# A change to a kernel

A Trainium2 kernel in raw Bass. Each change is traced through the code before it is run; then its result is given, and at the end why.

## The inputs

From the reference program:

~~~python
D_MODEL = 1024
BATCH = 1
SEQ = 256
DEPTH = 2
GRID_W = 64
CTX_LEN = 256
N_MIXERS = 2
N_HEADS = 16
N_KV_HEADS = 4
HEAD_DIM = D_MODEL // N_HEADS
GROUP = N_HEADS // N_KV_HEADS
Q_DIM = N_HEADS * HEAD_DIM
KV_DIM = N_KV_HEADS * HEAD_DIM
WINDOW = 128
BLOCK = 128
ROPE_THETA = 10000.0
ROPE_QUARTER = HEAD_DIM // 4
CONV_WIDTH = 3
D_FF = 2816
N_MOD = 9
RMS_EPS = 1e-6
NEG_INF = -1e30
HALF_STEP = 0.5
DEPTH_2 = 1
HEAD_DIM_2 = 64
ROPE_DIM = HEAD_DIM_2 // 4
ROPE_THETA_2 = 500000.0
NORM_EPS = 1e-6
ATTN_SCALE = HEAD_DIM_2 ** -0.5
NSA_HEADS = 8
NSA_GROUPS = 2
NSA_REP = NSA_HEADS // NSA_GROUPS
CMP_LEN = 32
CMP_STRIDE = 16
CMP_HIDDEN = 256
SEL_BLOCK = 64
SEL_TOPN = 8
WINDOW_2 = 512
WIN_QBLOCK = 128
NSA_QCHUNK = 64
MOBA_HEADS = 8
MOBA_BLOCK = 256
MOBA_TOPK = 3
MOBA_QCHUNK = 16
PAD_MULT = 256
D_FF_2 = ((-(-8 * D_MODEL // 3)) + 255) // 256 * 256
PLE_DIM = 256
IN_COLS = sum(IN_SPLITS)
IN_CUTS = tuple(int(c) for c in np.cumsum(IN_SPLITS)[:-1])
def setup_inputs(seed=0):
    out = dict(first_inputs(seed))
    for name, value in second_inputs(seed + 1).items():
        if name != "x":
            out[name + "_2"] = value
    return out
def setup_inputs(seed=0):
    import zlib
    import numpy as np
    out = dict(_drawn_inputs(seed))
    spreads = {}
    factors = {'attn_sink': 8.0,
     'nsa_q_gain_2': 7.18,
     'nsa_kc_gain_2': 8.0,
     'nsa_ks_gain_2': 8.0,
     'nsa_kw_gain_2': 8.0,
     'nsa_pe_k_2': 8.0,
     'nsa_pe_v_2': 3.951,
     'moba_q_gain_2': 7.178,
     'moba_k_gain_2': 8.0,
     'g_ple_2': 3.98}
    for name, (base, spread) in spreads.items():
        noise = np.random.default_rng([zlib.crc32(name.encode()), seed]).standard_normal(out[name].shape)
        drawn = base * np.exp(spread * noise) if base else spread * noise
        out[name] = __import__('jax').numpy.asarray(drawn.astype(out[name].dtype))
    for name, factor in factors.items():
        out[name] = (out[name] * factor).astype(out[name].dtype)
    return out
~~~

## The kernel

This version passes the check below. Parts that the changes do not touch are left out, as marked.

~~~python
from collections import namedtuple
from contextlib import ExitStack
import concourse.bass as bass
from concourse import mybir
F32 = mybir.dt.float32
F32R = mybir.dt.float32r
I32 = mybir.dt.int32
ALU = mybir.AluOpType
ACT = mybir.ActivationFunctionType
P = 128
D = 1024
NC = D // P
S = 256
T2 = 2 * S
D_FF = 2816
FFN_HALVES = (10, 12)
HID = max(FFN_HALVES)
assert sum(FFN_HALVES) * P == D_FF
N_MOD = 9
# ... lines 20 to 26 left out
PI_SAFE = 3.1415925
PARTS = ((0, 0), (0, 1), (1, 0))
N_FIRST = 2 * NC
N_MODS = 2 * N_MOD * NC
NT = 14
# ... lines 32 to 38 stand in the diff
    def phase(name, ul, elems, src=None, at=0, cols=COLS[X]):
        first[name] = len(units)
        for n in ul:
            units.append(Unit(name, n, src or name, at + n, elems, cols))
    def ffn(f, gu, dn):
        n0, n1 = FFN_HALVES
        if f < 3:
            k = APART[f]
            phase(f"gu{f}ax", range(k), UNIT, gu)
            phase(f"gu{f}az", range(k), UNIT, gu, cols=COLS[Z])
            phase(f"gu{f}a", range(k, n0), UNIT, gu, cols=BOTH)
            phase(f"dn{f}a", range(NC), n0 * P, dn + "a", cols=BOTH)
            phase(f"gu{f}b", range(n1), UNIT, gu, n0, BOTH)
            phase(f"dn{f}bx", range(NC), n1 * P, dn + "b")
            phase(f"dn{f}bz", range(NC), n1 * P, dn + "b", cols=COLS[Z])
        else:
            phase(f"gu{f}a", range(n0), UNIT, gu)
            phase(f"dn{f}a", range(NC), n0 * P, dn + "a")
            phase(f"gu{f}b", range(n1), UNIT, gu, n0)
            phase(f"dn{f}b", range(NC), n1 * P, dn + "b")
# ... lines 59 to 66 left out
    phase("attn_kvx", range(2), UNIT, "attn_kv")
    phase("attn_q", range(NC // 2), UNIT)
    phase("attn_kvz", range(2), UNIT, "attn_kv", cols=COLS[Z])
    phase("attn_o", range(NC // 2), UNIT)
    ffn(3, "gu11", "dn11")
    phase("w_in_a", range(8), UNIT)
    phase("w_in_b", range(2), UNIT)
    phase("w_in_c", range(2), UNIT)
    phase("w_in_d", range(8), UNIT)
    phase("w_up", range(4), UNIT)
    phase("w_out", range(4), UNIT)
    ffn(4, "gu2", "dn2")
    phase("ple_gate", range(4), UNIT)
    phase("ple_proj", range(1), UNIT)
    return units, first
UNITS, FIRST = weight_units()
COUNT = {name: sum(u.phase == name for u in UNITS) for name in FIRST}
def phase_units(*names):
    return [u for name in names for u in range(FIRST[name], FIRST[name] + COUNT[name])]
def numbered(units, start=0):
# ... lines 87 to 93 stand in the diff
assert made == N_MODS
def mods_by(u):
    return sum(len(g) for v, g in MOD_OF.items() if v < u)
GU = [f"gu{f}{h}" for f in range(5) for h in "ab"] + [f"gu{f}a{s}" for f in range(3) for s in "xz"]
GATED = numbered(sorted(phase_units("conv_cux", "conv_cuz", *GU)))
HALVED = numbered(sorted(phase_units("conv_b", *GU)))
CONV = numbered(phase_units("conv_cux", "conv_cuz"))
def halves_by(tile, *names):
    return max(HALVED[u] + 1 for u in phase_units(*[n for n in names if n in FIRST]) if UNITS[u].ul == tile)
def sum_out(o):
    return 2 * o + 1
def sum_in(i):
    return 2 * i if i < 7 else i + 6
def build(nc, t, out, vec_at):
    pe, dve, act, sp, pool = nc.tensor, nc.vector, nc.scalar, nc.sync, nc.gpsimd
# ... lines 109 to 111 left out
    def sem(name):
        return nc.alloc_semaphore(name)
# ... lines 114 to 126 left out
    tok = sb("tok", [P, 9])
    stats = sb("stats", [P, 5, 64])
    y = sb("y", [P, NC, T2])
    mod_raw = [sb(f"mod_raw{j}", [P, D]) for j in range(2)]
    mod_sb = sb("mod_sb", [P, N_MODS, 2])
    cond = sb("cond", [P, NC, 2])
    ab = sb("ab", [P, 2, NC, 2])
    ps_g = mem.enter_context(nc.psum_tensor("ps_g", [P, 4, 512], F32))
    ps_s = mem.enter_context(nc.psum_tensor("ps_s", [P, 4, 512], F32))
# ... lines 136 to 139 left out
    h1 = [sb(f"h{j}", [P, NC, T2], F32R, b1) for j in range(2)]
    wide = sb("wide", [P, 2, 2, S + 2], F32, b1)
    cond_b = sb("cond_b", [P, 2, D], F32, b1)
    early1 = ExitStack()
    w_scale = [y[:].rearrange("p a (b n) -> p (a b) n", n=P).rearrange("p (m k) n -> p m k n", m=4),
               sb("w_scale", [P, 4, NC, P], F32, early1)[:]]
    w_shift = sb("w_shift", [P, NC, D], F32, early1)
# ... lines 147 to 153 left out
    hid1 = [sb(f"hid{j}", [P, HID, T2], F32R, b1) for j in range(2)]
# ... lines 155 to 177 left out
    b_mod = vecs[:, vec_at["b_mod"]:vec_at["b_mod"] + 2 * N_MODS].rearrange("p (m s) -> p m s", s=2)
    dump = ps_s[:, 2:4, :].rearrange("p a n -> p (a n)")
# ... lines 180 to 198 left out
    def mod_at(layer, k):
        a = (layer * N_MOD + k) * NC
        return mod_sb[:, a:a + NC, :]
    def g_at(layer, n):
        a = vec_at["norm_g"] + (layer * 6 + n) * 2 * NC
        return vecs[:, a:a + 2 * NC].rearrange("p (c s) -> p c s", s=2)
    def compress_w(kv, jp):
        if kv == 1:
            return yt[:, jp, :]
        if jp < 8:
            return x[:, jp, S:T2]
        return mod_raw[(jp - 8) // 4][:, S * (jp % 4):S * (jp % 4) + S]
    IN = [(0, 0, 0), (0, 3, 2), (0, 6, 4), (1, 0, 0), (1, 3, 2), (1, 6, 4)]
    IN2 = {6: "g_mix", 7: "g_ffn", 8: "g_ple"}
    OUT = [(0, 2, 1, 0.5), (0, 5, 3, 1.0), (0, 8, 5, 0.5), (1, 2, 1, 0.5), (1, 5, 3, 1.0), (1, 8, 5, 0.5)]
    def stream_of(u):
        return Z if UNITS[u].cols == COLS[Z] else X
    def slot(p, s):
        return pair_slots[p % 2][:, :, COLS[s]]
# ... lines 218 to 224 stand in the diff
        "outz": ("v01", "23", "Vab", "cd", ""),
        "kvq": ("v", "01", "23", "V", "ab", "cd", ""),
    }
    Item = namedtuple("Item", "q k n mask sink neg_sink weight v tile half qt first last open close")
    items1, items2 = [], []
    for tile in range(NC):
        for half in range(2):
            head = (tile // 4) * 8 + half * 4 + tile % 4
            kvh = head // 4
            for qt in range(2):
                rws = slice(half * HD, (half + 1) * HD)
                items1.append(Item(
                    q1[rws, tile, qt * P:(qt + 1) * P], k1[rws, kvh // 2, :], T2, band[:, qt, :],
# ... lines 238 to 240 left out
    for tile in range(4):
        for half in range(2):
            head = half * 4 + tile
            rws = slice(half * HD, (half + 1) * HD)
            for qt in range(2):
# ... lines 246 to 251 left out
                for b, (kt_, vc_) in enumerate(((12, 0), (13, P))):
# ... lines 253 to 255 left out
    for j in range(4):
        for half in range(2):
            rws = slice(half * HD, (half + 1) * HD)
# ... lines 259 to 267 left out
        for it in items:
            closed.append(n)
            n += it.close
        return Attention(items, hid, b, kept, closed)
    att1 = attention_plan(items1, hid1, 0, 0)
# ... lines 273 to 279 stand in the diff
    cond_in = sem("cond_in")
    scale_in = [sem(f"scale_in{j}") for j in range(2)]
    shift_in = [sem(f"shift_in{j}") for j in range(NC)]
    raw_in = [sem(f"raw_in{j}") for j in range(2)]
    mod_in = [sem(f"mod_in{j}") for j in range(2)]
    hi_made, lo_made = sem("hi_made"), sem("lo_made")
# ... lines 286 to 292 stand in the diff
        [sem(f"{n}_{s}") for s in "xz"]
        for n in ("sq_made", "sq_added", "sums_done", "var_made", "std_made", "rstd_made", "spread"))
    ab_made = sem("ab_made")
    n_mult, n_shift, n_high, n_low, o_scaled, o_mult, o_added = (
        [sem(f"{n}_{s}") for s in "xz"]
        for n in ("n_mult", "n_shift", "n_high", "n_low", "o_scaled", "o_mult", "o_added"))
    conv_mid = sem("conv_mid")
    conv_step = sem("conv_step")
    pads_made = sem("pads_made")
    rot_turned, rot_made, rot_step = sem("rot_turned"), sem("rot_made"), sem("rot_step")
    neg_made = sem("neg_made")
    i_scores, i_top, i_max, i_exp, i_total, i_sum, i_normed, i_turned, i_copied, i_out, i_half, i_kept, i_sink = (
        sem(n) for n in ("i_scores", "i_top", "i_max", "i_exp", "i_total", "i_sum", "i_normed", "i_turned", "i_copied",
                         "i_out", "i_half", "i_kept", "i_sink"))
    gn_hi, gn_lo = sem("gn_hi"), sem("gn_lo")
    flat_made = sem("flat_made")
    angle_step, sines_made = sem("angle_step"), sem("sines_made")
    br_logits, br_sig, br_turned, br_copied, br_made = (
        sem(n) for n in ("br_logits", "br_sig", "br_turned", "br_copied", "br_made"))
    r_square, r_summed, r_var, r_std, r_rows, r_spread, r_normed = (
        sem(n) for n in ("r_square", "r_summed", "r_var", "r_std", "r_rows", "r_spread", "r_normed"))
    r_swapped, r_cos, r_sin, r_rotated = (sem(n) for n in ("r_swapped", "r_cos", "r_sin", "r_rotated"))
    c_first, c_hidden, c_turned, c_hid_c, c_second = (
        sem(n) for n in ("c_first", "c_hidden", "c_turned", "c_hid_c", "c_second"))
    kc_copied, vc_copied, kc_squared, kc_summed, kc_var, kc_std, kc_step, kc_swapped, kc_made = (
        sem(n) for n in ("kc_copied", "vc_copied", "kc_squared", "kc_summed", "kc_var", "kc_std", "kc_step",
                         "kc_swapped", "kc_made"))
    merge_a, merge_sum, merge_hi, merge_lo = (sem(n) for n in ("merge_a", "merge_sum", "merge_hi", "merge_lo"))
    p_hi, p_lo = sem("p_hi"), sem("p_lo")
    pair_done, pair_mult, pair_added = sem("pair_done"), sem("pair_mult"), sem("pair_added")
    def sync_program():
        for dst, src in ((vecs[:], t["vecs"]), (mats[:], t["mats"]), (swap2[:], t["swap2"])):
            sp.dma_start(dst, src).then_inc(consts_in, 16)
        sp.dma_start(cond_b[:], t["cond"].partition_broadcast(P)).then_inc(cond_in, 16)
# ... lines 327 to 342 stand in the diff
                sp.dma_start(mod_raw[g % 2][:], t["w_mod"][g]).then_inc(mod_in[g % 2], 16)
        for pair in range(NC // 2):
            two = slice(2 * pair, 2 * pair + 2)
            sp.wait_ge(pair_added, pair + 1)
            sp.dma_start(out[:, two, :], x[:, two, 0:S]).then_inc(stored, 16)
# ... lines 348 to 354 stand in the diff
                for k in range(NC):
                    mm = pe.matmul(ps_g[0:2, n, :], cond[:, k, :], w_scale[n][:, :, k, :],
                                   start=(k == 0), stop=(k == NC - 1))
                mm.then_inc(by_pe, 1)
                pe.wait_ge(copied_by_pe, n + 1)
                for m in range(4):
# ... lines 361 to 367 stand in the diff
                    mm = pe.matmul(ps_s[:, s, S + j:S + j + 1], pair_of(ssum, s)[:, a, j * P:(j + 1) * P],
                                   ones[:, 0:1], start=(a == 0), stop=(a == 1))
            mm.then_inc(sums_done[s], 1)
        def spread_out(r, s):
            pe.wait_ge(rstd_made[s], r + 1)
            for j in range(2):
                mm = pe.matmul(ps_s[:, s, j * P:(j + 1) * P],
                               tok[:, 4 * s + 2 + j:4 * s + 3 + j].to_broadcast([P, P]), ident, start=True, stop=True)
            mm.then_inc(spread[s], 1)
        def rstd(r, s):
            sums(r, s)
            spread_out(r, s)
        def normed(i, s):
            return lambda k: pe.wait_ge(n_low[s], 4 * i + k // 2 + 1)
        def feature_unit(u, acts, kc, mt, ready=None, beside=None):
            w = [w_[u % 2][:, 0:kc * mt * P].rearrange("p (k n) -> p k n", k=kc) for w_ in (w_hi, w_lo)]
            cs = UNITS[u].cols
# ... lines 385 to 399 left out
        def token_unit(u, acts, beside=None):
# ... lines 401 to 403 left out
            for i in range(UNITS[u].cols.start // P, UNITS[u].cols.stop // P):
                for k in range(NC):
                    if beside is not None:
                        beside(i * NC + k)
                    for n, (wp, ap) in enumerate(PARTS):
                        mm = pe.matmul(ps_g[:, 2 * (u % 2) + i // 2, S * (i % 2):S * (i % 2) + S],
                                       acts[ap][:, k, i * P:(i + 1) * P], w[wp][:, k, :],
                                       start=(k == 0 and n == 0), stop=(k == NC - 1 and n == 2))
                    if k == NC // 2 - 1 and (i + 1) * P == UNITS[u].cols.stop:
                        mm.then_inc(half_done, 1)
            mm.then_inc(unit_done, 1)
        def feature_phase(name, acts, kc, mt, ready=None, beside=None):
            for n, u in enumerate(phase_units(name)):
                feature_unit(u, acts, kc, mt, ready if n == 0 else None,
                             None if beside is None else lambda at, n=n: beside(n, at))
        def norms_at(s, o, sums_o, spread_o, i, sums_i, spread_i):
            def beside(n, at):
                if (n, at) == sums_o:
                    sums(sum_out(o), s)
                if (n, at) == spread_o:
                    spread_out(sum_out(o), s)
                if (n, at) == sums_i:
                    sums(sum_in(i), s)
                if (n, at) == spread_i:
                    spread_out(sum_in(i), s)
            return beside
# ... lines 430 to 436 stand in the diff
                              norms_at(Z, i - 1, (0, 12), (1, 0), i, (4, 6), (4, 14)))
                feature_phase(f"gu{f}az", h, NC, 2, normed(i, Z))
            feature_phase(f"gu{f}a", h, NC, 2, normed(i, X) if f >= 3 else None)
            feature_phase(f"dn{f}a", hid, n0, 1, lambda k: pe.wait_ge(
                half_lo, halves_by(k, f"gu{f}a", f"gu{f}ax", f"gu{f}az")))
            feature_phase(f"gu{f}b", h, NC, 2)
            by_tile = lambda k: pe.wait_ge(half_lo, halves_by(k, f"gu{f}b"))
            if f < 3:
                o = (0, 2, 3)[f]
                feature_phase(f"dn{f}bx", hid, n1, 1, by_tile)
                feature_phase(f"dn{f}bz", hid, n1, 1, None,
                              norms_at(X, o, (1, 1), (1, 9), o + 1, (4, 11), (5, 3)))
            else:
                feature_phase(f"dn{f}b", hid, n1, 1, by_tile)
        def conv():
            feature_phase("conv_cux", h1, NC, 2, normed(1, X), norms_at(Z, 0, (0, 12), (1, 0), 1, (4, 10), (5, 1)))
            feature_phase("conv_cuz", h1, NC, 2, normed(1, Z))
            feature_phase("conv_b", h1, NC, 2)
            b = HALVED[FIRST["conv_b"]]
            feature_phase("conv_outx", hid1, NC, 2, lambda k: pe.wait_ge(half_lo, b + k // 2 + 1))
            feature_phase("conv_outz", hid1, NC, 2, None,
# ... lines 458 to 464 left out
        def attention(a):
            N = len(a.items)
            def scores(i):
# ... lines 468 to 470 left out
                pe.matmul(ps_g[:, i % 3, 0:it.n], it.q, it.k, start=True, stop=True).then_inc(i_scores, 1)
# ... lines 472 to 481 left out
            def outputs(i):
# ... lines 483 to 485 left out
                if it.open and a.closed[i] >= 2:
                    pe.wait_ge(i_kept, a.kept + a.closed[i] - 1)
# ... lines 488 to 500 left out
            pe.wait_ge(i_kept, a.kept + a.items[-1].tile + 1)
# ... lines 502 to 625 left out
        def up_phase():
            for u in phase_units("w_up"):
                w = [w_[u % 2][:].rearrange("p (k n) -> p k n", k=NC) for w_ in (w_hi, w_lo)]
                for src in range(2):
# ... lines 630 to 632 left out
                    for m in range(2):
                        for k in range(4):
                            for n, (wp, ap) in enumerate(PARTS):
                                mm = pe.matmul(ps_g[:, 2 * (u % 2) + m, src * S:(src + 1) * S],
# ... lines 637 to 639 left out
        def ple():
            feature_phase("ple_gate", h2, NC, 2, normed(8, X))
            u = FIRST["ple_proj"]
# ... lines 643 to 645 left out
            pe.wait_ge(lo_made, 2 * u + 2)
            for pair in range(NC // 2):
                for m in (2 * pair, 2 * pair + 1):
                    for k in range(2):
                        for n, (wp, ap) in enumerate(PARTS):
# ... lines 651 to 661 stand in the diff
        ffn(2, 3, h1, hid1)
        attn_layer()
        rstd(sum_out(4), X)
        rstd(sum_in(5), X)
        ffn(3, 5, h1, hid1)
        rstd(sum_out(5), X)
        rstd(sum_in(6), X)
# ... lines 669 to 672 left out
        attention(att2)
        up_phase()
        feature_phase("w_out", h2, NC, 2, lambda k: pe.wait_ge(merge_lo, k // 2 + 1))
        rstd(sum_in(7), X)
        ffn(4, 7, h2, hid2)
# ... lines 678 to 703 stand in the diff
                cols = slice(n * half, (n + 1) * half)
                dve.wait_ge(hi_made, 2 * u + n + 1)
                dve.tensor_tensor(w_lo[u % 2][:, cols], w_raw[u % 2][:, cols], w_hi[u % 2][:, cols].bitcast(F32),
                                  ALU.subtract).then_inc(lo_made, 1)
        def low_split(u):
            low_half(u, 0)
            low_half(u, 1)
        def low_ahead(u):
            low_half(u + 3, 0)
        def low_put_off(u):
            low_half(u + 2, 1)
            low_ahead(u)
# ... lines 716 to 722 stand in the diff
            dve.tensor_scalar(var, ps_s[:, s, S:S + 2], 1.0 / D, EPS, ALU.mult, ALU.add).then_inc(var_made[s], 1)
            dve.wait_ge(std_made[s], r + 1)
            dve.reciprocal(rstd, var).then_inc(rstd_made[s], 1)
        def spread_of(s):
            return ps_s[:, s:s + 1, 0:S].to_broadcast([P, 2, S])
        def mods_there(layer, k):
            needed = 2 * ((layer * N_MOD + k + 1) * NC - N_FIRST)
            if needed > 0:
                dve.wait_ge(mod_step, needed)
        def root_out(o, s):
            if s == X:
                layer, k, n, weight = OUT[o]
                mods_there(layer, k)
# ... lines 736 to 743 stand in the diff
                                         ALU.add, ALU.mult).then_inc(ab_made, 1)
            root(sum_in(i), s)
        def out_pairs(o, s, pairs):
            for p in pairs:
                dve.wait_ge(o_scaled[s], 4 * o + p + 1)
                if p == 0:
                    dve.wait_ge(spread[s], sum_out(o) + 1)
                dve.tensor_tensor(slot(p, s), slot(p, s), spread_of(s), ALU.mult).then_inc(o_mult[s], 1)
# ... lines 752 to 755 left out
        def in_mult(i, s, p):
            if p == 0:
                dve.wait_ge(spread[s], sum_in(i) + 1)
            if p >= 2:
                dve.wait_ge(n_low[s], 4 * i + p - 1)
            if i < 6:
                dve.tensor_tensor(slot(p, s), x[:, 2 * p:2 * p + 2, COLS[s]], spread_of(s),
                                  ALU.mult).then_inc(n_mult[s], 1)
# ... lines 764 to 779 left out
        def beside(code, o, i, s, h):
            if "v" in code:
                root_out(o, s)
            out_pairs(o, s, [int(c) for c in code if c.isdigit()])
            if "V" in code:
                root_in(i, s)
            for p in range(4):
                if "abcd"[p] in code:
                    in_pair(i, s, h, p)
# ... lines 789 to 793 left out
        def turn_of(u, hid=None, keep_off=False):
# ... lines 795 to 798 left out
            if ph[:2] == "gu":
# ... lines 800 to 802 left out
                dve.tensor_tensor(prod[:, j, cs], gate_tmp[:, j, cs], ps_g[:, 2 * j + 1, cs],
                                  ALU.mult).then_inc(evac, 1)
            elif ph[:7] == "conv_cu":
# ... lines 806 to 808 left out
                dve.tensor_tensor(wide[:, j, s, 1:S + 1], gate_tmp[:, j, cs], ps_g[:, 2 * j + 1, cs],
                                  ALU.mult).then_inc(evac, 1)
            elif ph == "conv_b":
                dve.wait_ge(unit_done, u + 1)
                dve.wait_ge(half_lo, HALVED[u])
                dve.tensor_tensor(prod[:], y[:, 2 * ul:2 * ul + 2, :], ps_g[:, 2 * j:2 * j + 2, :],
                                  ALU.mult).then_inc(evac, 1)
            elif ph == "dn4a" or ph[:2] == "dn" and ph[3] == "b":
                d = x[:, ul, cs] if ph[2] == "4" else y[:, ul, cs]
                dve.wait_ge(unit_done, u + 1)
                if ph == "dn4b":
                    dve.wait_ge(evac, FIRST["dn4a"] + ul + 1)
                dve.tensor_tensor(d, d, ps_g[:, 2 * j, cs], ALU.add).then_inc(evac, 1)
            elif ph == "w_out":
                d = x[:, 2 * ul:2 * ul + 2, 0:S]
                dve.wait_ge(unit_done, u + 1)
                dve.tensor_tensor(d, d, ps_g[:, 2 * j:2 * j + 2, 0:S], ALU.add).then_inc(evac, 1)
# ... lines 826 to 831 left out
            elif ph[:7] == "conv_cu":
                for n, tap in enumerate((0, 2)):
# ... lines 834 to 837 left out
                    dve.scalar_tensor_tensor(y[:, ul, cs], wide[:, j, s, tap:tap + S], vec("conv_w", tap * NC + ul),
                                             y[:, ul, cs], ALU.mult, ALU.add).then_inc(conv_step, 1)
# ... lines 840 to 850 left out
        def window(us, codes, o, i, s, hid=None):
            beside(codes[0], o, i, s, h1)
            for u, code in zip(us, codes[1:], strict=True):
                turn_of(u, hid)
                beside(code, o, i, s, h1)
                low_ahead(u)
        def rotate1(rr, src, dst):
# ... lines 858 to 862 left out
            dve.tensor_tensor(dst, src, cos, ALU.mult).then_inc(rot_step, 1)
            dve.tensor_tensor(m1, ps_s[:, 2, :].rearrange("p (a n) -> p a n", a=2), sin,
                              ALU.mult).then_inc(rot_step, 1)
            dve.wait_ge(rot_step, 2 * rr + 2)
            dve.tensor_tensor(dst, dst, m1, ALU.add).then_inc(rot_made, 1)
        def attention(a):
# ... lines 869 to 904 left out
            def keep_low(i):
                it = a.items[i]
                if it.close:
                    n = a.closed[i]
                    dve.wait_ge(i_half, a.kept + n + 1)
                    dve.tensor_tensor(a.hid[1][:, it.tile, 0:S], ps_s[:, n % 2, 0:S],
                                      a.hid[0][:, it.tile, 0:S].bitcast(F32), ALU.subtract).then_inc(i_kept, 1)
# ... lines 912 to 922 left out
        def attn_layer():
# ... lines 924 to 942 left out
            dve.tensor_copy(k1[:, :, S:T2], k_raw[:, :, S:T2]).then_inc(rot_made, 1)
            dve.tensor_scalar(vec("neg_sink", 0, 16), vec("sink", 0, 16), -1.0, None, ALU.mult).then_inc(neg_made, 1)
# ... lines 945 to 978 left out
        def normalise_rows(pairs):
            for n, pair in enumerate(pairs):
                dve.wait_ge(r_spread, pair + 1)
                for j in (2 * pair, 2 * pair + 1):
                    dve.scalar_tensor_tensor(qk[:, j, :], qk[:, j, :], vec("qk_gain", j),
                                             ps_s[:, BANKS[n], S * (j % 2):S * (j % 2) + S],
                                             ALU.mult, ALU.mult).then_inc(r_normed, 1)
        def rotate2(pairs, n0):
            for n, pair in enumerate(pairs):
# ... lines 988 to 990 left out
                dve.tensor_tensor(ring[pair % 4].rearrange("p (a n) -> p a n", a=2),
                                  ps_s[:, BANKS[n0 + n], :].rearrange("p (a n) -> p a n", a=2),
                                  rope2[:, 1:2, :].to_broadcast([P, 2, S]), ALU.mult).then_inc(r_sin, 1)
# ... lines 994 to 999 left out
        def projections():
            turns(phase_units("w_in_a", "w_in_b"))
            dve.wait_ge(loads2_in, 16 * 11)
            dve.wait_ge(evac, FIRST["w_in_c"])
# ... lines 1004 to 1021 left out
            dve.tensor_scalar(comp[:, 0, :, 0], comp[:, 0, :, 0], vec("any_block"), None,
                              ALU.mult).then_inc(br_made, 1)
            dve.wait_ge(r_summed, 2)
            dve.tensor_scalar(rows[:], ps_s[0:2 * NT, 0, 0:S], 1.0 / HD, EPS, ALU.mult, ALU.add).then_inc(r_var, 1)
# ... lines 1026 to 1045 left out
            dve.tensor_scalar(kc_tmp, ps_s[:, 1, KC], 1.0 / HD, EPS, ALU.mult, ALU.add).then_inc(kc_var, 1)
# ... lines 1047 to 1049 left out
            dve.scalar_tensor_tensor(kc, kc, vec("kc_gain"), kc_tmp, ALU.mult, ALU.mult).then_inc(kc_step, 1)
# ... lines 1051 to 1055 left out
            dve.tensor_tensor(kc_tmp, ps_s[:, 1, KC], rope2[:, 1, ends], ALU.mult).then_inc(kc_step, 1)
            dve.tensor_tensor(kc, kc, rope2[:, 0, ends], ALU.mult).then_inc(kc_step, 1)
            dve.wait_ge(kc_step, 4)
            dve.tensor_tensor(kc, kc, kc_tmp, ALU.add).then_inc(kc_made, 1)
        def up_phase():
            for u in phase_units("w_up"):
# ... lines 1062 to 1066 left out
                dve.tensor_tensor(pa, gates[:, 2 * ul:2 * ul + 2, :], ps_g[:, 2 * j:2 * j + 2, 0:S],
                                  ALU.mult).then_inc(merge_a, 1)
                dve.tensor_tensor(pb, gates[:, 2 * ul + NC:2 * ul + NC + 2, :], ps_g[:, 2 * j:2 * j + 2, S:T2],
                                  ALU.mult).then_inc(evac, 1)
# ... lines 1071 to 1079 left out
                low_ahead(u)
        def ple():
# ... lines 1082 to 1085 left out
            dve.wait_ge(evac, FIRST["ple_proj"])
            for pair in range(NC // 2):
                two = slice(2 * pair, 2 * pair + 2)
                dve.wait_ge(pair_done, pair + 1)
                dve.tensor_tensor(yt[:, two, :], gates[:, two, :], ps_g[:, pair, :].rearrange("p (b n) -> p b n", b=2),
                                  ALU.mult).then_inc(pair_mult, 1)
                dve.wait_ge(pair_mult, pair + 1)
                dve.tensor_tensor(x[:, two, 0:S], x[:, two, 0:S], yt[:, two, :], ALU.add).then_inc(pair_added, 1)
        def last_of(name):
            return phase_units(name)[-1]
# ... lines 1096 to 1112 stand in the diff
        window(phase_units("conv_cux"), BESIDE["cux"], 0, 1, Z)
        turns(phase_units("conv_cuz"))
        dve.wait_ge(conv_step, 2 * len(CONV))
        turns(phase_units("conv_b"), hid1)
        turns(phase_units("conv_outx"))
        window(phase_units("conv_outz"), BESIDE["outz"], 1, 2, X)
        window(phase_units("gu1ax"), BESIDE["gux"], 1, 2, Z, hid1)
        ffn_units(1, hid1)
        window(phase_units("dn1bz"), BESIDE["dnz"], 2, 3, X)
        window(phase_units("gu2ax"), BESIDE["gux"], 2, 3, Z, hid1)
        ffn_units(2, hid1)
        window(phase_units("dn2bz"), BESIDE["dnz"], 3, 4, X)
        attn_layer()
        between(4, 5, h1)
        low_put_off(last_of("attn_o"))
        ffn_units(3, hid1, last_off=True)
# ... lines 1129 to 1135 left out
        dve.wait_ge(evac, FIRST["gu4a"])
# ... lines 1137 to 1139 left out
        dve.wait_ge(evac, FIRST["ple_gate"])
# ... lines 1141 to 1143 left out
    def scalar_program():
# ... lines 1145 to 1153 left out
        def grows(u):
            return UNITS[u].elems > UNITS[u - 2].elems
        def high_split(u):
            high_half(u, 0)
            high_half(u, 1)
# ... lines 1159 to 1163 left out
        def squares(r, s, p, src):
            if p == 0 and r:
                act.wait_ge(sums_done[s], r)
            if p >= 2:
                act.wait_ge(sq_added[s], 3 * r + p - 1)
            act.activation(pair_of(ssum if p == 0 else sq, s), src[:, 2 * p:2 * p + 2, COLS[s]],
                           ACT.Square).then_inc(sq_made[s], 1)
        def first_mods():
            act.wait_ge(consts_in, 48)
            act.activation(cond[:], vec("cond", 0, 2 * NC).rearrange("p (k s) -> p k s", s=2),
# ... lines 1174 to 1190 stand in the diff
            act.activation(var, var, ACT.Sqrt).then_inc(std_made[s], 1)
        def sqrt_ready():
            act.activation(tok[:, 8:9], tok[:, 8:9], ACT.Sqrt)
        def scaled(o, s, p):
            if p >= 2:
                act.wait_ge(o_added[s], 4 * o + p - 1)
            for a in range(2):
                ins = act.activation(slot(p, s)[:, a, :], y[:, 2 * p + a, COLS[s]], ACT.Copy,
                                     scale=ab[:, 1, 2 * p + a, s:s + 1])
            ins.then_inc(o_scaled[s], 1)
        def root_out(o, s):
            act.wait_ge(ab_made, 2 * o + 2)
            scaled(o, s, 0)
            scaled(o, s, 1)
            root(sum_out(o), s)
        def given_back(o, s, p):
            act.wait_ge(o_added[s], 4 * o + p + 1)
            squares(sum_out(o) + 1, s, p, x)
            if p < 2:
# ... lines 1210 to 1215 stand in the diff
                for a in range(2):
                    c = 2 * p + a
                    ins = act.activation(slot(p, s)[:, a, :], slot(p, s)[:, a, :], ACT.Identity,
                                         bias=mod_at(layer, k)[:, c, s:s + 1], scale=ab[:, 0, c, s:s + 1])
                ins.then_inc(n_shift[s], 1)
                act.wait_ge(n_shift[s], 4 * i + p + 1)
            act.activation(h[0][:, 2 * p:2 * p + 2, COLS[s]], slot(p, s), ACT.Copy).then_inc(n_high[s], 1)
        def beside(code, o, i, s, h):
            if "v" in code:
                root_out(o, s)
            for c in code:
                if c.isdigit():
                    given_back(o, s, int(c))
            if "V" in code:
                root(sum_in(i), s)
            for p in range(4):
                if "abcd"[p] in code:
                    taken_in(i, s, h, p)
        def between(o, i, h):
            sqrt_ready()
# ... lines 1236 to 1239 left out
        def turn_of(u, hid=None, keep_off=False):
# ... lines 1241 to 1250 left out
            elif ph[:2] == "dn" and ph[3] == "a" and ph != "dn4a":
                act.wait_ge(unit_done, u + 1)
                act.activation(y[:, ul, cs], ps_g[:, 2 * j, cs], ACT.Copy).then_inc(evac, 1)
# ... lines 1254 to 1257 left out
            elif ph[:7] == "attn_kv":
                act.wait_ge(unit_done, u + 1)
                if ul == 0:
                    act.activation(k_raw[:, :, cs], ps_g[:, 2 * j:2 * j + 2, cs], ACT.Copy).then_inc(evac, 1)
# ... lines 1262 to 1304 left out
        def window(us, codes, o, i, s, hid=None):
            if "v" in codes[0]:
                sqrt_ready()
            beside(codes[0], o, i, s, h1)
            for u, code in zip(us, codes[1:], strict=True):
                turn_of(u, hid)
                if grows(u + 3):
                    beside(code, o, i, s, h1)
                    high_ahead(u)
                else:
                    high_ahead(u)
                    beside(code, o, i, s, h1)
        def attention(a):
# ... lines 1318 to 1341 left out
            for s in range(N + 6):
                if s < N:
                    exponent(s)
                if 0 <= s - 3 < N:
                    copy_turned(s - 3)
                if 0 <= s - 6 < N:
                    keep_high(s - 6)
        def attn_layer():
            act.wait_ge(mod_step, 2 * (N_MODS - N_FIRST))
            act.dma_start(band, t["band"]).then_inc(band_in, 16)
            act.dma_start(rope1, t["rope1"]).then_inc(rope1_in, 16)
            window(phase_units("attn_kvx", "attn_q"), BESIDE["kvq"], 3, 4, Z)
            kz, vz = phase_units("attn_kvz")
            turn_of(kz)
            high_ahead(kz)
            turn_of(vz)
            attention(att1)
            high_ahead(vz)
            act.wait_ge(i_kept, NC)
            turns(phase_units("attn_o"), last_off=True)
        def second_loads():
            loads = [
                (x[:, :, S:T2], t["cw1"][0].rearrange("p (k n) -> p k n", k=8)),
                (mod_raw[0][:], t["cw1"][1][:, 0:1024]),
                (mod_raw[1][:], t["cw1"][1][:, 1024:2048]),
# ... lines 1367 to 1383 left out
        def projections():
            turns(phase_units("w_in_a", "w_in_b"))
            act.wait_ge(loads2_in, 16 * 11)
            act.wait_ge(evac, FIRST["w_in_c"])
# ... lines 1388 to 1423 left out
            turn_of(d[6])
# ... lines 1425 to 1432 left out
            turn_of(d[7])
        def up_phase():
            for u in phase_units("w_up"):
                ul = UNITS[u].ul
# ... lines 1437 to 1439 left out
                high_ahead(u)
        def last_of(name):
            return phase_units(name)[-1]
        def ffn_units(f, hid, last_off=False):
# ... lines 1444 to 1452 stand in the diff
        window(phase_units("dn0bz"), BESIDE["dnz"], 0, 1, X)
        window(phase_units("conv_cux"), BESIDE["cux"], 0, 1, Z)
        turns(phase_units("conv_cuz"))
        turns(phase_units("conv_b"), hid1)
        turns(phase_units("conv_outx"))
        window(phase_units("conv_outz"), BESIDE["outz"], 1, 2, X)
        window(phase_units("gu1ax"), BESIDE["gux"], 1, 2, Z, hid1)
        ffn_units(1, hid1)
        window(phase_units("dn1bz"), BESIDE["dnz"], 2, 3, X)
        window(phase_units("gu2ax"), BESIDE["gux"], 2, 3, Z, hid1)
        ffn_units(2, hid1)
        window(phase_units("dn2bz"), BESIDE["dnz"], 3, 4, X)
        attn_layer()
        between(4, 5, h1)
        high_put_off(last_of("attn_o"))
        ffn_units(3, hid1, last_off=True)
        sqrt_ready()
        beside("v0123", 5, 6, X, h2)
        second_loads()
        sqrt_ready()
# ... lines 1473 to 1486 left out
    def pool_program():
# ... lines 1488 to 1497 left out
        def window(codes, o, s, per_pair):
            for n, code in enumerate(codes):
                if per_pair and n and n % per_pair == 0:
                    add(sum_out(o), Z, n // per_pair - 1)
                for c in code:
                    if c.isdigit():
                        add(sum_out(o) + 1, s, int(c))
        def cosines(pairs):
            for pair in pairs:
                two = qk[:, 2 * pair:2 * pair + 2, :]
                pool.wait_ge(r_swapped, pair + 1)
                pool.tensor_tensor(two, two, rope2[:, 0:1, :].to_broadcast([P, 2, S]), ALU.mult).then_inc(r_cos, 1)
# ... lines 1510 to 1544 left out
def layout(i):
# ... lines 1546 to 1589 left out
    tok = np.arange(S)
# ... lines 1591 to 1659 left out
~~~

## The check

Each version is built for the chip and then run in the instruction-level simulator with its race detector on. The run must end, and the outputs must be finite and agree with the reference within bounds. A version can fail by a data race, a semaphore race, a deadlock, NaN or inf, wrong values, a read of memory that it has not written, or a refusal by the build. The simulator fills memory that was never written with NaN and refuses most reads of bytes that still belong to an earlier tile.

## Change 1, to the kernel above

~~~diff
--- before.py
+++ after.py
@@ -32,7 +32,7 @@
 X, Z = 0, 1
 COLS = (slice(0, S), slice(S, T2))
 BOTH = slice(0, T2)
-APART = (4, 7, 7)
+APART = (6, 7, 7)
 Unit = namedtuple("Unit", "phase ul src at elems cols")
 def weight_units():
     units, first = [], {}
@@ -87,7 +87,7 @@
     return {u: start + n for n, u in enumerate(units)}
 MOD_OF, made = {}, N_FIRST
 for name, n in (("gu0a", 2), ("dn0a", 1), ("gu0b", 2), ("conv_b", 2), ("gu1a", 2), ("dn1a", 1), ("gu1b", 2),
-                ("gu2a", 2), ("dn2a", 1), ("gu2b", 2)):
+                ("gu2a", 2), ("dn2a", 1), ("gu2b", 2), ("gu3b", 1)):
     for u in phase_units(name):
         MOD_OF[u] = range(made, min(made + n, N_MODS))
         made = MOD_OF[u].stop
@@ -218,7 +218,7 @@
     def pair_of(a, s):
         return a[:, s, :].rearrange("p (a n) -> p a n", a=2)
     BESIDE = {
-        "first": ("", "a", "bc", "d", ""),
+        "first": ("", "", "V", "", "ab", "cd", ""),
         "dnz": ("", "v", "01", "23", "V", "a", "b", "cd", ""),
         "gux": ("v", "0", "12", "3", "V", "ab", "cd", ""),
         "cux": ("v", "0", "1", "23", "V", "ab", "cd", "", ""),
@@ -273,7 +273,7 @@
     att2 = attention_plan(items2, hid2, len(items1), NC)
     turned = [ps_g[:, 3, :], ps_s[:, 2, :], ps_s[:, 3, :]]
     consts_in = sem("consts_in")
-    x_in = sem("x_in")
+    x_in, ctx_in = sem("x_in"), sem("ctx_in")
     band_in, rope1_in = sem("band_in"), sem("rope1_in")
     loads2_in = sem("loads2_in")
     stored = sem("stored")
@@ -286,7 +286,7 @@
     half_done, unit_done, evac = sem("half_done"), sem("unit_done"), sem("evac")
     gate_made, half_hi, half_lo = sem("gate_made"), sem("half_hi"), sem("half_lo")
     cond_made = sem("cond_made")
-    mod_step, first_mod = sem("mod_step"), sem("first_mod")
+    mod_step, first_mod = sem("mod_step"), [sem(f"first_mod_{s}") for s in "xz"]
     by_pe, copied_by_pe, first_turned = sem("by_pe"), sem("copied_by_pe"), sem("first_turned")
     first_kept = sem("first_kept")
     sq_made, sq_added, sums_done, var_made, std_made, rstd_made, spread = (
@@ -327,16 +327,22 @@
         def shifts(a, b):
             for g in range(a, b):
                 sp.dma_start(w_shift[:, g, :], t["w_mod"][g]).then_inc(shift_in[g], 16)
-        sp.dma_start(w_scale[0], t["w_scale"][0]).then_inc(scale_in[0], 16)
-        sp.dma_start(x[:, :, 0:S], t["x"]).then_inc(x_in, 16)
-        shifts(0, 4)
-        sp.dma_start(x[:, :, S:T2], t["ctx"]).then_inc(x_in, 16)
-        sp.dma_start(w_scale[1], t["w_scale"][1]).then_inc(scale_in[1], 16)
-        shifts(4, NC)
-        for u, unit in enumerate(UNITS):
+        def weights(u):
+            unit = UNITS[u]
             if u >= 2:
                 sp.wait_ge(lo_made, 2 * (u - 2) + 2)
             sp.dma_start(w_raw[u % 2][:, 0:unit.elems], t[unit.src][unit.at]).then_inc(raw_in[u % 2], 16)
+        sp.dma_start(x[:, :, 0:S], t["x"]).then_inc(x_in, 16)
+        sp.dma_start(w_scale[0], t["w_scale"][0]).then_inc(scale_in[0], 16)
+        shifts(0, 4)
+        sp.dma_start(w_scale[1], t["w_scale"][1]).then_inc(scale_in[1], 16)
+        weights(0)
+        shifts(4, NC)
+        sp.dma_start(x[:, :, S:T2], t["ctx"]).then_inc(ctx_in, 16)
+        for u in range(1, len(UNITS)):
+            weights(u)
+            if u - 3 in MOD_OF and UNITS[u - 3].phase == "gu3b":
+                sp.wait_ge(i_kept, NC)
             for g in MOD_OF.get(u - 3, ()):
                 if g >= N_FIRST + 2:
                     sp.wait_ge(mod_step, 2 * (g - N_FIRST - 1))
@@ -348,7 +354,6 @@
         sp.wait_ge(stored, 16 * (NC // 2))
     def tensor_program():
         def first_mods():
-            pe.wait_ge(consts_in, 48)
             pe.wait_ge(cond_made, 1)
             for n in range(2):
                 pe.wait_ge(scale_in[n], 16)
@@ -361,7 +366,11 @@
                     mm = pe.transpose(ps_g[:, 2 + n, 2 * m:2 * m + 2], ring[n][0:2, m * P:(m + 1) * P],
                                       ident[0:2, 0:2])
                 mm.then_inc(first_turned, 1)
+                if n == 0:
+                    spread_out(sum_in(0), X)
         def sums(r, s):
+            if r == 0:
+                pe.wait_ge(consts_in, 48)
             pe.wait_ge(sq_added[s], 3 * (r + 1))
             for j in range(2):
                 for a in range(2):
@@ -430,7 +439,8 @@
         def ffn(f, i, h, hid):
             n0, n1 = FFN_HALVES
             if f == 0:
-                feature_phase("gu0ax", h, NC, 2, normed(i, X))
+                feature_phase("gu0ax", h, NC, 2, normed(i, X),
+                              norms_at(Z, -1, None, None, 0, (2, 6), (3, 6)))
                 feature_phase("gu0az", h, NC, 2, normed(i, Z))
             elif f < 3:
                 feature_phase(f"gu{f}ax", h, NC, 2, normed(i, X),
@@ -651,11 +661,8 @@
                             mm = pe.matmul(ps_g[:, pair, S * (m % 2):S * (m % 2) + S], w[wp][:, k, m * P:(m + 1) * P],
                                            hid2[ap][:, k, :], start=(k == 0 and n == 0), stop=(k == 1 and n == 2))
                 mm.then_inc(pair_done, 1)
+        sums(sum_in(0), X)
         first_mods()
-        sums(sum_in(0), X)
-        sums(sum_in(0), Z)
-        spread_out(sum_in(0), X)
-        spread_out(sum_in(0), Z)
         ffn(0, 0, h1, hid1)
         conv()
         ffn(1, 2, h1, hid1)
@@ -678,26 +685,33 @@
         rstd(sum_in(8), X)
         ple()
     def vector_program():
-        def products(w, g, done, before):
-            for s in range(2):
-                if s == 0 and before:
-                    dve.wait_ge(done, before - 1)
-                dve.tensor_tensor_reduce(dump if s == 0 else w, w, cond_b[:, s, :], 1.0, b_mod[:, g, s:s + 1],
-                                         ALU.mult, ALU.add, mod_sb[:, g, s:s + 1]).then_inc(done, 1)
+        def product(w, g, s, into):
+            return dve.tensor_tensor_reduce(into, w, cond_b[:, s, :], 1.0, b_mod[:, g, s:s + 1],
+                                            ALU.mult, ALU.add, mod_sb[:, g, s:s + 1])
+        def first_products(tiles, s):
+            for g in tiles:
+                if s == X:
+                    dve.wait_ge(shift_in[g], 16)
+                    if g:
+                        dve.wait_ge(first_mod[X], g)
+                product(w_shift[:, g, :], g, s, dump if s == X else w_shift[:, g, :]).then_inc(first_mod[s], 1)
+        def first_scales(n):
+            tiles = slice(NC + 4 * n, NC + 4 * n + 4)
+            dve.wait_ge(first_turned, n + 1)
+            dve.tensor_tensor(mod_sb[:, tiles, :], ps_g[:, 2 + n, 0:8].rearrange("p (m s) -> p m s", s=2),
+                              b_mod[:, tiles, :], ALU.add).then_inc(first_kept, 1)
         def first_mods():
-            dve.memset(tok[:], 1.0).then_inc(first_kept, 1)
+            dve.memset(tok[:, 8:9], 1.0).then_inc(first_kept, 1)
             dve.wait_ge(consts_in, 48)
+            root(sum_in(0), X)
             dve.wait_ge(cond_made, 2)
-            for n in range(2):
-                for g in range(4 * n, 4 * n + 4):
-                    dve.wait_ge(shift_in[g], 16)
-                    products(w_shift[:, g, :], g, first_mod, 2 * g)
-                tiles = slice(NC + 4 * n, NC + 4 * n + 4)
-                dve.wait_ge(first_turned, n + 1)
-                dve.tensor_tensor(mod_sb[:, tiles, :], ps_g[:, 2 + n, 0:8].rearrange("p (m s) -> p m s", s=2),
-                                  b_mod[:, tiles, :], ALU.add).then_inc(first_kept, 1)
+            first_products(range(4), X)
+            first_scales(0)
+            low_split(0)
+            first_products(range(4, NC), X)
+            first_scales(1)
             dve.wait_ge(first_kept, 3)
-            dve.wait_ge(first_mod, 2 * NC)
+            first_scale_of_norm()
         def low_half(u, n):
             if u < len(UNITS):
                 half = UNITS[u].elems // 2
@@ -716,7 +730,11 @@
         def mod_products(g):
             n = g - N_FIRST
             dve.wait_ge(mod_in[g % 2], 16 * (n // 2 + 1))
-            products(mod_raw[g % 2][:], g, mod_step, 2 * n)
+            w = mod_raw[g % 2][:]
+            if n:
+                dve.wait_ge(mod_step, 2 * n - 1)
+            product(w, g, X, dump).then_inc(mod_step, 1)
+            product(w, g, Z, w).then_inc(mod_step, 1)
         def root(r, s):
             var, rstd = tok[:, 4 * s:4 * s + 2], tok[:, 4 * s + 2:4 * s + 4]
             dve.wait_ge(sums_done[s], r + 1)
@@ -736,8 +754,12 @@
                 dve.scalar_tensor_tensor(ab[:, 1], mod_at(layer, k), weight, g_at(layer, n),
                                          ALU.mult, ALU.mult).then_inc(ab_made, 1)
             root(sum_out(o), s)
+        def first_scale_of_norm():
+            layer, k, n = IN[0]
+            dve.scalar_tensor_tensor(ab[:, 0], mod_at(layer, k + 1), 1.0, g_at(layer, n),
+                                     ALU.add, ALU.mult).then_inc(ab_made, 1)
         def root_in(i, s):
-            if s == X and i < 6:
+            if s == X and 0 < i < 6:
                 layer, k, n = IN[i]
                 mods_there(layer, k + 1)
                 dve.scalar_tensor_tensor(ab[:, 0], mod_at(layer, k + 1), 1.0, g_at(layer, n),
@@ -1096,17 +1118,23 @@
         def ffn_units(f, hid, last_off=False):
             turns(phase_units(*[n for n in (f"gu{f}az", f"gu{f}a", f"dn{f}a", f"gu{f}b", f"dn{f}bx", f"dn{f}b")
                                 if n in FIRST]), hid, last_off)
-        first_mods()
         dve.memset(wide[:, :, :, 0:1], 0.0).then_inc(pads_made, 1)
         dve.memset(wide[:, :, :, S + 1:S + 2], 0.0).then_inc(pads_made, 1)
-        dve.wait_ge(x_in, 32)
-        root_in(0, X)
-        root_in(0, Z)
-        low_split(0)
+        dve.wait_ge(x_in, 16)
+        first_mods()
         beside("abcd", None, 0, X, h1)
         low_split(1)
         low_half(2, 0)
-        window(phase_units("gu0ax"), BESIDE["first"], None, 0, Z, hid1)
+        dve.wait_ge(ctx_in, 16)
+        first_products((2, 3), Z)
+        dve.wait_ge(first_mod[Z], 2)
+        for n, u in enumerate(phase_units("gu0ax")):
+            turn_of(u, hid1)
+            beside(BESIDE["first"][n + 1], None, 0, Z, h1)
+            if n < 3:
+                first_products(((4, 5), (6, 7), (0, 1))[n], Z)
+                dve.wait_ge(first_mod[Z], 2 * n + 4)
+            low_ahead(u)
         ffn_units(0, hid1)
         window(phase_units("dn0bz"), BESIDE["dnz"], 0, 1, X)
         dve.wait_ge(pads_made, 2)
@@ -1174,17 +1202,17 @@
                            ACT.Silu).then_inc(cond_made, 1)
             act.wait_ge(cond_in, 16)
             act.activation(cond_b[:], cond_b[:], ACT.Silu).then_inc(cond_made, 1)
+            act.wait_ge(x_in, 16)
+            for p in range(4):
+                squares(sum_in(0), X, p, x)
+            act.wait_ge(first_kept, 1)
+            sqrt_ready()
+            root(sum_in(0), X)
             for n in range(2):
                 act.wait_ge(by_pe, n + 1)
                 act.activation(ring[n][0:2, :], ps_g[0:2, n, :], ACT.Copy).then_inc(copied_by_pe, 1)
                 if n == 0:
-                    act.wait_ge(x_in, 32)
-                    for s in (X, Z):
-                        for p in range(4):
-                            squares(sum_in(0), s, p, x)
-            high_split(0)
-            high_split(1)
-            act.wait_ge(first_kept, 1)
+                    high_split(0)
         def root(r, s):
             var = tok[:, 4 * s:4 * s + 2]
             act.wait_ge(var_made[s], r + 1)
@@ -1210,6 +1238,8 @@
                 scaled(o, s, p + 2)
         def taken_in(i, s, h, p):
             act.wait_ge(n_mult[s], 4 * i + p + 1)
+            if i == 0:
+                act.wait_ge(first_mod[s], NC)
             if i < 6:
                 layer, k, n = IN[i]
                 act.wait_ge(ab_made, 2 * i + 1)
@@ -1444,9 +1474,11 @@
             turns(phase_units(*[n for n in (f"gu{f}az", f"gu{f}a", f"dn{f}a", f"gu{f}b", f"dn{f}bx", f"dn{f}b")
                                 if n in FIRST]), hid, last_off)
         first_mods()
-        root(sum_in(0), X)
-        root(sum_in(0), Z)
         beside("abcd", None, 0, X, h1)
+        high_split(1)
+        act.wait_ge(ctx_in, 16)
+        for p in range(4):
+            squares(sum_in(0), Z, p, x)
         high_half(2, 0)
         window(phase_units("gu0ax"), BESIDE["first"], None, 0, Z, hid1)
         ffn_units(0, hid1)
~~~

### Trace

1. The hunks, in the diff's order.
   - `APART[0]` goes from 4 to 6: unit counts of gu0ax, gu0az and gu0a.
   - The `MOD_OF` list gains `("gu3b", 1)`.
   - `BESIDE["first"]` becomes seven codes.
   - `x_in` is split into `x_in` and `ctx_in`; `first_mod` becomes one semaphore per stream.
   - SP: loads reordered, `weights(u)` factored out, and a wait on `i_kept` before the gu3b modulation loads.
   - PE: the `consts_in` wait moves into `sums`, `spread_out(X)` moves into `first_mods`, and Z sums and spread move beside gu0ax.
   - DVE: `products` is split by stream, `first_scales` and `first_scale_of_norm` are added, the memset covers column 8 of `tok` only, and the opening sequence is reordered.
   - ACT: X squares and root move into `first_mods`, `taken_in` gains a `first_mod` wait, and Z squares move after the X norm.

2. Unit counts. gu0ax is units 0 to 5, gu0az 6 to 11, and gu0a `range(6, 10)`, four units. ACT's `window(phase_units("gu0ax"), BESIDE["first"], ...)` zips six units with codes[1:], which are "", "V", "", "ab", "cd", "": six, so `strict=True` holds. The DVE loop indexes n+1 from 1 to 6, also in range.

3. Modulation tiles. N_MODS is 2*9*8 = 144 and N_FIRST is 16, so 128 are made late. gu0a gives 4*2 = 8 (made 24), dn0a 8 (32), gu0b 12*2 = 24 (56). conv_b handles two tiles a unit (`y[:, 2 * ul:2 * ul + 2, :]`), so 4 units give 8 (64). gu1a has 3 units, 6 (70); dn1a 8 (78); gu1b 24 (102); gu2a 6 (108); dn2a 8 (116); gu2b 24 (140). gu3b then takes 140, 141, 142, 143, and its other eight units get empty ranges. `assert made == N_MODS` holds. Before the change gu0a gave 12, and gu2b ended at 144.

4. Opening on PE, ACT and DVE: can it lock? PE begins with `sums(0, X)`, waiting for `consts_in` 48 and `sq_added[X]` 3. ACT does both Silu calls, waits for `x_in` 16 and issues four squares, waits `first_kept` 1 (the memset), then `root`. DVE's memset comes before `root(sum_in(0), X)`, which waits `sums_done`, makes var, waits `std_made`, makes rstd. PE then waits `cond_made` and `scale_in`, and matmuls into ps_g banks 0 and 1. ACT's ring copies follow its root. PE's spread after n = 0 waits `rstd_made[X]`, which DVE made before any product. No cycle shows here. The pool's adding lines are left out.

5. Does anything in this opening read unwritten memory? Columns 0 to 7 of `tok` lose their memset. `var` is written by `tensor_scalar` before ACT's Sqrt reads it, and `rstd` by `reciprocal` before PE's broadcast; column 8 is still set and its semaphore waited for. All columns printed as read have a writer first.

6. First products. For X, `dump` (ps_s banks 2 and 3) is rewritten each g, with `dve.wait_ge(first_mod[X], g)` between. Sums and spread use ps_s banks 0 and 1, so no shared bank. Z writes `w_shift[:, g, :]` in place, for tiles 2,3, then 4,5, 6,7, 0,1, reaching counts 2, 4, 6, 8 under `2 * n + 4`. Each tile's X product, its earlier reader, is on the same engine, which has since waited for `first_kept` 3, raised by `first_scales(1)` after all the X products, and `shift_in[g]` was waited for then. ACT's Z shift runs at code "ab", after unit 3, and waits `first_mod[Z]` 8, reached on DVE after unit 2. It closes. How w_shift aliases later buffers is in left-out lines.

7. Z norm beside gu0ax. PE does the sums at unit 2, k-count 6, and the spread at unit 3. DVE's "V" comes after turn 1 and waits `sums_done[Z]`. That needs PE to reach unit 2, hence `lo_made` for unit 2. `low_half(2, 0)` is issued before the loop; the second half belongs with turn 0, judging by `low_put_off`, whose `low_half(u + 2, 1)` stands for what a turn normally does; the turn's own line is left out. ACT's "V" has the same place. `ab_made` receives one count from `first_scale_of_norm` and none from `root_in(0, ...)`, which is called only for Z and so fails `s == X`, so `2 * i + 1` = 1 still matches.

8. `x_in` and `ctx_in` waits. Each now has one load of 16. DVE and ACT wait for `x_in` 16 before X work and `ctx_in` 16 before Z squares; DVE also waits `ctx_in`. No wait on 32 remains in the printed lines.

9. Who waits for the last modulation tiles? Step 3 places 140 to 143 in gu3b, and `ffn(3, "gu11", "dn11")` comes after attn_o. Each tile counts `mod_step` up by 2, so the count before gu3b is 2*(140-16) = 248, and only after four gu3b tiles does it reach 256. Reader `root_out(5)` needs `mods_there(1, 8)`: 2*(18*8-16) = 256, after ffn 3, which suits. Another reader is in ACT's `attn_layer`, untouched by the diff: `act.wait_ge(mod_step, 2 * (N_MODS - N_FIRST))`, which is 256. It stands at the head of the attention layer, before the `band` load, the kvq window and `attention(att1)`.

10. Can 256 come while ACT stands there? The loads for tiles 140 to 143 follow SP's `sp.wait_ge(i_kept, NC)`, 8. `i_kept` is raised by DVE's `keep_low` after `i_half`, in attention, which needs ACT's `exponent` and `keep_high`. Those are behind ACT's wait in its own program. `mod_products(140)` also waits `mod_in[0]` for that load. So ACT waits for 256, DVE's last eight increments wait for SP's load, SP waits for `i_kept` 8, and `i_kept` waits for ACT. The cycle is closed and no schedule avoids it. Before the change 256 was reached within gu2b, ahead of attention.

11. Weighing. The opening rearrangement closes wherever its lines are printed; aliasing of `w_shift` and the pool's adds remain unseen. The ACT wait for 256 against a ceiling of 248 is certain on every schedule. The forecast is that the kernel builds, runs through ffn 2 and its norm window, and then stops for ever at the attention layer.

Verdict before the run: it deadlocks (chance of passing: 4 in 100).

### Result

The version deadlocked.

~~~text
DeadlockException: Deadlock detected!
simulate(): machine quiescent with 43 timeline(s) still parked — deadlock:
  core 0 I-18931: parked on SemWait { wait: SyncWait { sync_type: semaphore, id: 147, ant_name: Some("std_made_z"), wait_mode: sem_ge_imm, wait_value: Some(8), wait_reg: None }, receive_overhead_ns: 7 }
  core 0 I-23104: parked on SemWait { wait: SyncWait { sync_type: semaphore, id: 131, ant_name: Some("mod_step"), wait_mode: sem_ge_imm, wait_value: Some(256), wait_reg: None }, receive_overhead_ns: 4 }
  core 0 I-24943: parked on SemWait { wait: SyncWait { sync_type: semaphore, id: 139, ant_name: Some("sq_made_z"), wait_mode: sem_ge_imm, wait_value: Some(34), wait_reg: None }, receive_overhead_ns: 35 }
  core 0 I-690: parked on SemWait { wait: SyncWait { sync_type: semaphore, id: 123, ant_name: Some("lo_made"), wait_mode: sem_ge_imm, wait_value: Some(378), wait_reg: None }, receive_overhead_ns: 0 }
  core 0 I-9792: parked on SemWait { wait: SyncWait { sync_type: semaphore, id: 149, ant_name: Some("rstd_made_z"), wait_mode: sem_ge_imm, wait_value: Some(8), wait_reg: None }, receive_overhead_ns: 29 }
[cut]
~~~

## Trying a fix

Steps 9 and 10 found this. I-23104 is ACT's wait for mod_step 256; only 248 precedes gu3b. The std_made_z, rstd_made_z, sq_made_z and lo_made 378 waits stand behind it. The repair must wait only for products made before gu3b. The message is cut.

~~~diff
--- before.py
+++ after.py
@@ -1378,5 +1378,5 @@
                     keep_high(s - 6)
         def attn_layer():
-            act.wait_ge(mod_step, 2 * (N_MODS - N_FIRST))
+            act.wait_ge(mod_step, 2 * (MOD_OF[FIRST["gu3b"]].start - N_FIRST))
             act.dma_start(band, t["band"]).then_inc(band_in, 16)
             act.dma_start(rope1, t["rope1"]).then_inc(rope1_in, 16)
~~~

MOD_OF for the first gu3b unit starts at 140, so ACT waits for 248, reached in gu2b. The band and rope1 buffers likely lie in mod_raw, whose later loads SP holds until i_kept is 8. The last root_out still needs 256, made in gu3b. The risks are an alias with cond_b, which late products still read, and unseen races in the attention layer or after it. The edit probably suffices. Chance of passing: 85 in 100.

The patched version passed the check.

The run confirms that waiting for 248 is enough: the patched version passed, though it was not run on a chip. The patch cures the fault and gives up nothing of the change, since the last four tiles still come in gu3b. That `band` and `rope1` lie in `mod_raw` was a guess at left-out lines, which a pass alone does not prove. The printed lines show no other place to mend.

## Why change 1 failed

The deciding rule is the code's arithmetic: a wait for at least a count can end only if the increments that do not themselves depend on it reach that count. Before the change gu2b ended at tile 144, so the grand total was reached ahead of attention. A chip would hang too: the Trainium skill's page on debugging hangs lists unsatisfiable semaphore waits as a usual cause (not run).

The trace in hindsight. The forecast was right, by the right cause. Steps 3, 9 and 10 decided it. One link in step 10 is not how the run stopped: "SP waits for `i_kept` 8". SP never gets there: each `weights(u)` from unit 2 on waits for `lo_made` of unit u-2, and DVE is parked in the attention layer's first window, with the attention units, gu3a and dn3a still before gu3b. The cycle is shorter: ACT waits for DVE's last products, and DVE waits for ACT's Sqrt. The pass of the patched version bears out steps 4 to 8 for the simulator, including what they left open about `w_shift` and the pool's adds. Step 7 rested partly on a left-out line, and step 3 inferred conv_b's four units.

To carry over. When work is moved to a later phase, recompute the count every existing wait on its semaphore can have reached at that wait, above all waits written with a grand total that the change leaves untouched.
